# A change to a kernel

A Trainium2 kernel in Tile. Each change is traced through the code before it is run; then its result is given, and at the end why.

## The inputs

From the reference program:

~~~python
D_MODEL = 1024
BATCH = 1
SEQ = 512
DEPTH = 1
PLE_DIM = 256
MLA_HEADS = 8
MLA_NOPE_DIM = 64
MLA_ROPE_DIM = 32
MLA_V_DIM = 64
Q_LORA_RANK = 384
KV_LORA_RANK = 256
SB_HEADS = 8
SB_HEAD_DIM = 64
MLA_WIDTH = MLA_HEADS * MLA_V_DIM
SB_WIDTH = SB_HEADS * SB_HEAD_DIM
MIX_WIDTH = MLA_WIDTH + SB_WIDTH
IN_SPLITS = (Q_LORA_RANK,
             Q_LORA_RANK + KV_LORA_RANK,
             Q_LORA_RANK + KV_LORA_RANK + MLA_ROPE_DIM,
             Q_LORA_RANK + KV_LORA_RANK + MLA_ROPE_DIM + SB_WIDTH,
             Q_LORA_RANK + KV_LORA_RANK + MLA_ROPE_DIM + 2 * SB_WIDTH)
IN_COLS = Q_LORA_RANK + KV_LORA_RANK + MLA_ROPE_DIM + 3 * SB_WIDTH
ROPE_THETA = 10000.0
Q_BLOCK = 128
N_EXPERTS = 32
TOP_K = 4
D_FF = 1024
SWIGLU_LIMIT = 7.0
SWIGLU_ALPHA = 1.702
EXPERT_BLOCK = 128
RMS_EPS = 1e-6
MAX_POS_OFFSET = 4096
kernel_name = "hybrid_mla_stickbreak_moe_ple"
_drawn_inputs = setup_inputs
def setup_inputs(seed: int = 0) -> dict:
    key = jax.random.key(seed)
    ks = jax.random.split(key, 24)
    def nrm(k, shape, scale):
        return jax.random.normal(k, shape, jnp.float32) * scale
    def gain(k, shape):
        return 1.0 + 0.05 * jax.random.normal(k, shape, jnp.float32)
    offsets = jax.random.randint(ks[2], (BATCH, 1), 0, MAX_POS_OFFSET, dtype=jnp.int32)
    positions = offsets + jnp.arange(SEQ, dtype=jnp.int32)[None, :]
    return {
        'x': nrm(ks[0], (BATCH, SEQ, D_MODEL), 1.0),
        'p': nrm(ks[1], (DEPTH, BATCH, SEQ, PLE_DIM), 1.0),
        'positions': positions,
        'w_in': nrm(ks[3], (DEPTH, D_MODEL, IN_COLS), D_MODEL ** -0.5),
        'g_attn': gain(ks[4], (DEPTH, D_MODEL)),
        'g_cq': gain(ks[5], (DEPTH, Q_LORA_RANK)),
        'w_uq': nrm(ks[6], (DEPTH, Q_LORA_RANK, MLA_HEADS * (MLA_NOPE_DIM + MLA_ROPE_DIM)), Q_LORA_RANK ** -0.5),
        'g_ckv': gain(ks[7], (DEPTH, KV_LORA_RANK)),
        'w_ukv': nrm(ks[8], (DEPTH, KV_LORA_RANK, MLA_HEADS * (MLA_NOPE_DIM + MLA_V_DIM)), KV_LORA_RANK ** -0.5),
        'g_out_mla': gain(ks[9], (DEPTH, MLA_WIDTH)),
        'g_out_sb': gain(ks[10], (DEPTH, SB_WIDTH)),
        'w_o': nrm(ks[11], (DEPTH, MIX_WIDTH, D_MODEL), MIX_WIDTH ** -0.5),
        'g_moe': gain(ks[12], (DEPTH, D_MODEL)),
        'w_router': nrm(ks[13], (DEPTH, D_MODEL, N_EXPERTS), D_MODEL ** -0.5),
        'b_router': nrm(ks[14], (DEPTH, N_EXPERTS), 0.01),
        'w_gu': nrm(ks[15], (DEPTH, N_EXPERTS, D_MODEL, 2 * D_FF), D_MODEL ** -0.5),
        'b_gu': nrm(ks[16], (DEPTH, N_EXPERTS, 2 * D_FF), 0.01),
        'w_dn': nrm(ks[17], (DEPTH, N_EXPERTS, D_FF, D_MODEL), D_FF ** -0.5),
        'b_dn': nrm(ks[18], (DEPTH, N_EXPERTS, D_MODEL), 0.01),
        'g_ple': gain(ks[19], (DEPTH, D_MODEL)),
        'w_ple_gate': nrm(ks[20], (DEPTH, D_MODEL, D_MODEL), D_MODEL ** -0.5),
        'w_ple_proj': nrm(ks[21], (DEPTH, PLE_DIM, D_MODEL), PLE_DIM ** -0.5),
        'g_final': gain(ks[22], (D_MODEL,)),
    }
def setup_inputs(seed=0):
    import zlib
    import numpy as np
    out = dict(_drawn_inputs(seed))
    spreads = {}
    factors = {'b_router': 2.859, 'b_gu': 8.0, 'b_dn': 8.0, 'g_ple': 8.0}
    for name, (base, spread) in spreads.items():
        noise = np.random.default_rng([zlib.crc32(name.encode()), seed]).standard_normal(out[name].shape)
        drawn = base * np.exp(spread * noise) if base else spread * noise
        out[name] = __import__('jax').numpy.asarray(drawn.astype(out[name].dtype))
    for name, factor in factors.items():
        out[name] = (out[name] * factor).astype(out[name].dtype)
    return out
~~~

## The kernel

This version passes the check below. Parts that the changes do not touch are left out, as marked.

~~~python
import math
from contextlib import ExitStack
import concourse.bass as bass
import concourse.tile as tile
from concourse import mybir
from concourse.bass import ds
from concourse._compat import with_exitstack
F32 = mybir.dt.float32
F16 = mybir.dt.float16
BF16 = mybir.dt.bfloat16
I32 = mybir.dt.int32
U32 = mybir.dt.uint32
# ... lines 13 to 16 left out
P = 128
D = 1024
SEQ = 512
NT = SEQ // P
KD = D // P
NE = 32
# ... lines 23 to 28 left out
CAPS = [128, 128] + [128] * 4 + [112] * 2 + [96] * 4 + [80] * 6 + [72] * 2 + [64] * 12
MAXBLK = 48
SHIFT = 1200
RUNS = [0, 1]
for _i in range(15):
    RUNS += [2 + _i, 31 - _i]
@with_exitstack
def hybrid_layer(ctx: ExitStack, tc: tile.TileContext, x, p, positions, w_in, g_attn, g_cq, w_uq, g_ckv,
                 w_ukv, g_out_mla, g_out_sb, w_o, g_moe, w_router, b_router, w_gu, b_gu, w_dn, b_dn,
                 g_ple, w_ple_gate, w_ple_proj, g_final, out):
    nc = tc.nc
    V, A, G, PE, SY = nc.vector, nc.scalar, nc.gpsimd, nc.tensor, nc.sync
    def bc(ap, n):
        return ap.to_broadcast(n)
    x, out = x[0], out[0]
    p = p[0, 0]
    w_in, w_uq, w_ukv, w_o = w_in[0], w_uq[0], w_ukv[0], w_o[0]
    w_gu, b_gu, w_dn, b_dn = w_gu[0], b_gu[0], w_dn[0], b_dn[0]
    cst = ctx.enter_context(tc.tile_pool(name="cst", bufs=1))
# ... lines 48 to 53 stand in the diff
    T16 = 6
    ap_ = att.enter_context(tc.tile_pool(name="att", bufs=1, reuse_waits="tile"))
    po = att.enter_context(tc.tile_pool(name="po", bufs=2, space=PSUM, reuse_waits="tile"))
    pz = att.enter_context(tc.tile_pool(name="pz", bufs=2, space=PSUM, reuse_waits="tile"))
    pm = att.enter_context(tc.tile_pool(name="pm", bufs=2, space=PSUM, reuse_waits="tile"))
    def tmp32():
        return ap_.tile([P, 512], F32, name="t32", tag="t32", bufs=6)
    def load(name, ap, kk, n, eng=None, pool=None):
        r = (pool or rawp).tile([P, 4096], F32, name="raw", tag="raw")
        v = r[:, :kk * n].rearrange("p (k n) -> p k n", k=kk)
        if ap is not None:
            (eng or SY).dma_start(v, ap)
        return v
    def split_pieces(v, n):
        t = hlp.tile([P, 2, 4096], F16, name="whl", tag="raw")
        hv, lv = (t[:, q].rearrange("p (k n) -> p k n", k=v.shape[1]) for q in range(2))
        w = v.shape[2] // n
        for m in range(n):
            q = slice(m * w, (m + 1) * w)
# ... lines 73 to 75 left out
    def split(v, scales=None, pool=None):
        kk, n = v.shape[1], v.shape[2]
        t = (pool or hlp).tile([P, 2, 4096], F16, name="whl", tag="raw")
        hv, lv = (t[:, q, :kk * n].rearrange("p (k n) -> p k n", k=kk) for q in range(2))
        if scales is None:
            for k in range(0, kk, -(-kk // 2)):
                q = slice(k, min(kk, k + -(-kk // 2)))
                A.activation(hv[:, q], v[:, q], AF.Copy, scale=SW)
                V.scalar_tensor_tensor(lv[:, q], v[:, q], SW, hv[:, q], op0=OP.mult, op1=OP.subtract)
        else:
            for k in range(kk):
                A.activation(hv[:, k], v[:, k], AF.Copy, scale=scales[:, k:k + 1])
                V.scalar_tensor_tensor(lv[:, k], v[:, k], scales[:, k:k + 1], hv[:, k], op0=OP.mult,
                                       op1=OP.subtract)
        return hv, lv
    def kview(ap):
        return ap.rearrange("(k p) f -> p k f", p=P)
    acc = cst.tile([P, NT, D], F32, name="acc")
    xv = x.rearrange("(i p) d -> p i d", p=P)
    for i in range(NT):
        SY.dma_start(acc[:, i], xv[:, i])
    wiv = kview(w_in)
    r_qs = load("qs", None, KD, 512)
    for m in range(4):
        SY.dma_start(r_qs[:, :, m * P:(m + 1) * P], wiv[:, :, 672 + m * P:672 + (m + 1) * P])
    posi = ap_.tile([NT, 2 * P], I32, name="posi", tag="t16h", bufs=T16)[:, :P]
    A.dma_start(posi, positions[0].rearrange("(i p) -> i p", p=P))
    t_ = tmp32()
    rows, jp, posr = t_[:48, :P], t_[:, P:2 * P], t_[:NT, 2 * P:3 * P]
    r0 = 0
    gcol = {}
    for name, g in (("attn", g_attn), ("cq", g_cq), ("ckv", g_ckv), ("om", g_out_mla), ("os", g_out_sb),
                    ("moe", g_moe), ("ple", g_ple)):
# ... lines 109 to 117 left out
    identb = ap_.tile([P, P], BF16, name="identb")
    V.tensor_copy(identb, identf)
    cmask = ap_.tile([P, P], BF16, name="cmask")
    V.tensor_scalar(cmask, jp, 0.0, NEG, op0=OP.is_gt, op1=OP.mult)
    smask = ap_.tile([P, P], BF16, name="smask")
    V.tensor_scalar(smask, jp, 0.0, NEG, op0=OP.is_le, op1=OP.mult)
    ntri = ap_.tile([P, P], F16, name="ntri")
# ... lines 125 to 129 left out
    before = cst.tile([P, P], F16, name="before")
    V.tensor_scalar(before, jp, 0.0, None, op0=OP.is_gt)
    slots = cst.tile([P, P], F16, name="slots")
    G.iota(slots, pattern=[[1, P]], base=-SHIFT, channel_multiplier=0, allow_small_or_imprecise_dtypes=True)
# ... lines 134 to 139 left out
    freq = ap_.tile([P, 16], F32, name="freq")
# ... lines 141 to 144 left out
    def rstd_of(ss, n, mul=1.0, name="rs"):
        w = ss.shape[1]
        r = small.tile([P, w], F32, name=name, bufs=4)
# ... lines 148 to 175 left out
    post = small.tile([P, NT], F32, name="post")
    V.tensor_copy(post, pps[:, :NT])
    t_ = tmp32()
    ang, nrd = (t_[:, q * 64:(q + 1) * 64].rearrange("p (i f) -> p i f", i=NT) for q in range(2))
# ... lines 180 to 190 left out
    sin_t = ap_.tile([P, NT, 16], F32, name="sin_t")
# ... lines 192 to 194 left out
    cos_t = ap_.tile([P, NT, 16], F32, name="cos_t")
    sin_i = A.activation(cos_t, ang, AF.Sin)
    junk = cst.tile([P, D], BF16, name="junk")
    epsc = cst.tile([P, 1], F32, name="epsc")
    V.memset(epsc, EPS)
    xs2 = [s8p.tile([P, 2, D], F32, name="xs", tag="s8") for _ in range(2)]
    xs = [xs2[i // 2][:, i % 2] for i in range(NT)]
    for i in range(NT):
        ss = small.tile([P, 1], F32, name="ss", bufs=4)
        A.activation(junk, acc[:, i], AF.Square, accum_out=ss)
        sq_ = A.activation(ss, ss, AF.Sqrt, scale=1.0 / D, bias=epsc)
        r = small.tile([P, 1], F32, name="rx", bufs=4)
        V.reciprocal(r, ss)
        V.tensor_scalar(xs[i], acc[:, i], r, None, op0=OP.mult)
    pl_ = A.preload_act_table_set("natural_log_exp_and_others")
# ... lines 210 to 217 stand in the diff
            PE.transpose(ps[:, i * P:(i + 1) * P], xs[i][:, k * P:(k + 1) * P], identf)
        hl(uTh[:, k], uTl[:, k], ps, gc("attn")[:, k:k + 1])
    sqh = s8p.tile([P, 8, SEQ], F16, name="sqh", tag="s8")
    sql = s8p.tile([P, 8, SEQ], F16, name="sql", tag="s8")
    def sb_unit(w, off, m, scale):
        ps = mmp()
        for k in range(KD):
            mm3(ps, w[0][:, k, m * P:(m + 1) * P], w[1][:, k, m * P:(m + 1) * P], uTh[:, k], uTl[:, k],
                k == 0, k == KD - 1)
        hl(sqh[:, off + m], sql[:, off + m], ps, scale / S)
    def tok_proj(ps, ah, al, w, c0, c1):
        kk = w[0].shape[1]
        for k in range(kk):
# ... lines 231 to 252 stand in the diff
        V.tensor_scalar(cs[:, :n], cs[:, :n], r, None, op0=OP.mult)
        if nr:
            V.tensor_scalar(kr[:, i], ps[:, n:n + nr], 1.0 / S, None, op0=OP.mult)
            rope(kr[:, i:i + 1], i, 1)
        def rest():
            tp = ptp()
            for k in range(n // P):
                PE.transpose(tp[:, k * P:(k + 1) * P], cs[:, k * P:(k + 1) * P], identf)
            hl(tk(th, i), tk(tl, i), tp[:, :n].rearrange("p (k t) -> p k t", t=P), SX)
        return rest
# ... lines 263 to 269 stand in the diff
        V.tensor_tensor(t2, x1, sb, op=OP.mult)
        V.tensor_tensor(x1, x1, cb, op=OP.mult)
        V.tensor_tensor(x2, x2, cb, op=OP.mult)
        V.tensor_tensor(x1, x1, t1, op=OP.subtract)
        V.tensor_tensor(x2, x2, t2, op=OP.add)
    wrt = ap_.tile([P, KD, NE], F32, name="wrt")
    SY.dma_start(wrt, kview(w_router[0]))
    brt = ap_.tile([P, NE], F32, name="brt")
    SY.dma_start(brt, b_router.to_broadcast([P, NE]))
    rmoe = ap_.tile([P, NT], F32, name="rmoe")
    M16 = rm.tile([P, NT, NE], F16, name="M16")
# ... lines 281 to 287 stand in the diff
    st256 = rm.tile([64, 2], F16, name="st256")
    def router_w():
        V.tensor_scalar(erow, slotf[:96, :NE].rearrange("p (o e) -> p o e", o=1).to_broadcast([96, 3, NE]), -1.0, 31.0,
                        op0=OP.mult, op1=OP.add)
        V.tensor_scalar(erow[:, :, 0:1], erow[:, :, 0:1], 200000.0, None, op0=OP.add)
        V.tensor_scalar(erow[:, :, 1:2], erow[:, :, 1:2], 100000.0, None, op0=OP.add)
        t96 = tmp32()[:96, :96]
        V.tensor_tensor(t96, erow.rearrange("p a e -> p (a e)"), identf[:96, :96], op=OP.mult)
        V.tensor_reduce(ecol, t96, axis=AX.X, op=OP.add)
        V.memset(permbd, 0.0)
        V.tensor_tensor(st256, identf[:64, 0:2], identf[:64, 32:34], op=OP.add)
        V.tensor_scalar(st256, st256, SW, None, op0=OP.mult)
        V.tensor_tensor(wrt, wrt, gc("moe").rearrange("p (k o) -> p k o", o=1).to_broadcast([P, KD, NE]), op=OP.mult)
        V.tensor_scalar(brt, brt, SX, None, op0=OP.mult)
    def bias_l():
        later["bgr"] = load("bgu", None, 1, 2 * D)[:, 0]
        for q in range(2):
            SY.dma_start(later["bgr"][q * 32:(q + 1) * 32], b_gu)
    def bias_w():
        b = later["bgr"]
        for c in range(0, 2 * D, 512):
            t = ap_.tile([P, 512], F16, name="bth", tag="t16h", bufs=T16)[32:64]
            A.activation(btab[0:32, c:c + 512], b[0:32, c:c + 512], AF.Copy, scale=SX)
            A.activation(t, b[32:64, c:c + 512], AF.Copy, scale=SX)
            V.scalar_tensor_tensor(btab[32:64, c:c + 512], b[32:64, c:c + 512], SX, t, op0=OP.mult, op1=OP.subtract)
    wq = {}
    vmh = ap_.tile([P, NT, 512], F16, name="vmh")
    vml = ap_.tile([P, NT, 512], F16, name="vml")
    kT = {}
    def head_transposes(t, th, tl):
        for g in range(2):
            ps = ptp()
            for h in range(4):
                PE.transpose(ps[:96, h * P:(h + 1) * P], t[:, g * 4 + h], identf)
            hl(th[:, g * 4:(g + 1) * 4], tl[:, g * 4:(g + 1) * 4],
# ... lines 323 to 330 stand in the diff
            ps = mmp()
            tok_proj(ps, tk(ckh, i), tk(ckl, i), wq["kv"], hg * 512, (hg + 1) * 512)
            v = ps.rearrange("p (h c) -> p h c", h=4)
            A.activation(t[:, hg * 4:(hg + 1) * 4, :64], v[:, :, :64], AF.Copy, scale=1.0 / S)
            vh = vmh[:, i, hg * 256:(hg + 1) * 256].rearrange("p (h c) -> p h c", h=4)
# ... lines 336 to 342 stand in the diff
            ps = mmp()
            tok_proj(ps[:, :384], tk(cqh, i), tk(cql, i), wq["q"], hg * 384, (hg + 1) * 384)
            A.activation(t[:, hg * 4:(hg + 1) * 4], ps[:, :384].rearrange("p (h c) -> p h c", h=4), AF.Copy,
                         scale=1.0 / S)
        rope(t[:, :, 64:], i, 8)
        later["q", i] = lambda: head_transposes(t, tk(qT[0][:96], i), tk(qT[1][:96], i))
    def tmp16():
        return (ap_.tile([P, 512], F16, name="t16h", tag="t16h", bufs=T16),
                ap_.tile([P, 512], F16, name="t16l", tag="t16l", bufs=T16))
    def sb_stages(i, hs, o):
        w = len(hs) * (i + 1) * P
        q_ = slice(i * P, (i + 1) * P)
        st = {}
        def blk(t, n, j):
# ... lines 357 to 381 left out
        def sums():
            for n in range(len(hs)):
                for j in range(i + 1):
                    for jj in range(j, i + 1):
                        for s_ in st["s"]:
                            PE.matmul(blk(st["z"], n, j), ntri if jj == j else nones, blk(s_, n, jj), start=False,
# ... lines 388 to 395 left out
        def pv():
            ah, al = st["a"]
            for n, h in enumerate(hs):
                for j in range(i + 1):
                    mm3(o()[:, h], blk(ah, n, j), blk(al, n, j), vsh[:, j, h * 64:(h + 1) * 64],
                        vsl[:, j, h * 64:(h + 1) * 64], j == 0, j == i)
        return scores, soft, sums, probs, pv
    mla_scale = 96 ** -0.5
    def mla_stages(i, hs, o, rsum):
# ... lines 405 to 407 left out
        def scores():
            qh, ql = (tk(t_, i) for t_ in qT)
            ps = pz.tile([P, 512], F32, name="s", tag="s")
            for m, h in enumerate(hs):
                r = ps[:, m * n:(m + 1) * n]
                mm3(r, qh[:96, h], ql[:96, h], kT[0][:96, h, :n], kT[1][:96, h, :n], True, False)
                PE.matmul(r[:, n - P:], identb, cmask, start=False, stop=True, skip_group_check=True)
            st["s"] = ps
        def soft():
            ps = st["s"]
            mx = small.tile([P, 4], F32, name="mx", bufs=4)
# ... lines 419 to 429 left out
        def parts():
# ... lines 431 to 439 left out
        return scores, soft, transposes, parts, pv
# ... lines 441 to 446 left out
    dense = []
    def fill(ns):
        while dense and ns > 0:
            c, f = dense.pop(0)
# ... lines 451 to 457 left out
    def rsum_of(i):
        if i not in rs_t:
            rs_t[i] = small.tile([P, 8], F32, name="rsum", bufs=3)
        return rs_t[i]
    def group_out(i, g):
        ps = acco.pop((i, g))
        o = ap_.tile([P, 512], F32, name="o", tag="qkt", bufs=2)
        if g == 0:
            rsum = rs_t.pop(i)
            rr = small.tile([P, 8], F32, name="rr")
            V.tensor_scalar(rsum, rsum, 1024.0 * SX, None, op0=OP.mult)
            V.reciprocal(rr, rsum)
            V.tensor_tensor(o.rearrange("p (h d) -> p h d", h=8), ps,
                            rr.rearrange("p (h o) -> p h o", o=1).to_broadcast([P, 8, 64]), op=OP.mult)
        else:
            A.activation(o, ps.rearrange("p h d -> p (h d)"), AF.Copy, scale=1.0 / (1024.0 * SX))
        ss = small.tile([P, 1], F32, name="sso", bufs=4)
# ... lines 475 to 477 left out
        def rest():
            if i not in mT:
                mT[i] = (ap_.tile([P, KD, P], F16, name="mTh", tag="m2", bufs=2),
                         ap_.tile([P, KD, P], F16, name="mTl", tag="m2", bufs=2))
# ... lines 482 to 492 left out
    def route_a(i):
        ss = small.tile([P, 1], F32, name="ssm", bufs=4)
        A.activation(junk, acc[:, i], AF.Square, accum_out=ss)
        G.tensor_scalar(rmoe[:, i:i + 1], ss, 1.0 / D, EPS, op0=OP.mult, op1=OP.add)
        G.tensor_tensor(rmoe[:, i:i + 1], rmoe[:, i:i + 1], mhalf[:, :1], op=OP.pow)
        hT = []
        for q in range(2):
# ... lines 500 to 504 left out
                V.tensor_copy(t, tp)
            else:
                A.activation(t, tp, AF.Copy)
            hT.append(t)
        later["h", i] = hT
    def route_b(i):
        hT = later.pop(("h", i))
        ps = mmp()
        for k in range(KD):
            PE.matmul(ps[:, :NE], hT[k // 4][:, (k % 4) * P:(k % 4 + 1) * P], wrt[:, k], start=k == 0, stop=k == KD - 1)
        lg = small.tile([P, NE], F32, name="lg")
        V.scalar_tensor_tensor(lg, ps[:, :NE], rmoe[:, i:i + 1], brt, op0=OP.mult, op1=OP.add)
        t8 = small.tile([P, 8], F32, name="t8v")
        i8 = small.tile([P, 8], U32, name="i8v")
        V.max(t8, lg)
# ... lines 520 to 526 stand in the diff
            V.tensor_reduce(M16[:, i], eq.rearrange("p k e -> p e k"), axis=AX.X, op=OP.add)
        for ii in range(NT - 1, i - 1, -1):
            PE.matmul(ps[:, NE:2 * NE], before if ii == i else onesm, M16[:, ii], start=ii == NT - 1, stop=ii == i)
        V.scalar_tensor_tensor(posf[:, i], M16[:, i], -float(SHIFT), ps[:, NE:2 * NE], op0=OP.mult, op1=OP.add)
        def gates():
            nmx = small.tile([P, 1], F32, name="nmx")
            V.tensor_scalar(nmx, t8[:, 0:1], -1.0 / SX, None, op0=OP.mult)
            ex = small.tile([P, NE], F32, name="ex")
            A.activation(ex, lg, AF.Exp, scale=1.0 / SX, bias=nmx)
            V.tensor_tensor(ex, ex, M16[:, i], op=OP.mult)
            gs = small.tile([P, 1], F32, name="gs")
            V.tensor_reduce(gs, ex, axis=AX.X, op=OP.add)
            V.reciprocal(gs, gs)
            V.tensor_scalar(gs, gs, SX, None, op0=OP.mult)
            hl(X3[:, i, 0], X3[:, i, 1], ex, gs)
        return gates
    def u_parts(i, q):
        c = slice(q * 512, (q + 1) * 512)
        un = tmp32()
        V.scalar_tensor_tensor(un, acc[:, i, c], rmoe[:, i:i + 1], gmb[:, c], op0=OP.mult, op1=OP.mult)
        hl(uhl[0][:, i, c], uhl[1][:, i, c], un, SX)
    def run_units(us, ns):
        n = len(us)
        for k in range(n + 2):
            now = us[k] if k < n else []
            prev = us[k - 1] if 0 < k <= n else []
            old = us[k - 2] if k >= 2 else []
            for u in prev:
                u[2]()
            for u in now:
                u[0]()
            for u in prev:
                u[3]()
            for u in now:
                u[1]()
# ... lines 562 to 567 stand in the diff
        else:
            gu = w_gu[ds(reg, 1)].rearrange("o d f -> (o d) f")
            dn = w_dn[ds(reg, 1)].rearrange("o d f -> (o d) f")
        gv, dv = kview(gu), kview(dn)
        r = []
        for q in (0, 2, 1, 3):
            r.append(lambda pool=None, q=q: load("gu", gv[:, :, q * 512:(q + 1) * 512], KD, 512, pool=pool))
        for q in range(2):
            r.append(lambda pool=None, q=q: load("dn", dv[:, q * 4:(q + 1) * 4], 4, D, pool=pool))
        return r
    loaders = {}
    wpv = kview(w_ple_gate[0])
    loaders["t"] = [lambda pool: load("pj", kview(w_ple_proj[0]), 2, D, pool=pool),
                    lambda pool: load("g0", wpv[:, :, :512], KD, 512, pool=pool),
                    lambda pool: load("g1", wpv[:, :, 512:], KD, 512, pool=pool)]
    def load_chunk(s_, q):
        if s_ not in loaders:
            reg = s_ if s_ < 2 else SY.value_load(order[0:1, s_:s_ + 1], min_val=0, max_val=NE - 1)
            loaders[s_] = chunk_loads(reg)
        return loaders[s_][q](pool=raw2 if nld % 4 >= 2 else rawp)
    jobs = [(s_, q) for s_ in RUNS for q in range(6)] + [("t", q) for q in range(3)]
    raws, parts = {}, {}
# ... lines 590 to 601 stand in the diff
        sb_unit(w_qs, 0, m, 0.5)
    w_ks = split(r_ks)
    r_vs = load("vs", wiv[:, :, 1696:2208], KD, 512)
    for m in range(4):
        sb_unit(w_ks, 4, m, 0.25)
    w_vs = split(r_vs)
    r_cq = load("cq", wiv[:, :, 0:384], KD, 384)
    for i in range(NT):
# ... lines 610 to 616 stand in the diff
        later["w"] = split(r_ckv)
        later["r_uq"] = load("uq", kview(w_uq), 3, 768)
    def uq_w():
        wq["kv"] = split(later["r_ukv"], gc("ckv", gw))
        wq["q"] = split(later["r_uq"], gc("cq", gw))
    def ukv_l():
        later["r_ukv"] = load("ukv", kview(w_ukv), 2, 1024)
    for i in range(NT):
        dense.append((3900, lambda i=i: c_first(i, w_cq, 384, 0, cqh, cql)))
        if i == 1:
            dense.append((0, ckv_w))
        if i:
            dense.append((200, lambda i=i: later[i - 1, 384]()))
    dense.append((0, ukv_l))
    for i in range(NT):
        dense.append((2900, lambda i=i: c_first(i, later["w"], 256, 32, ckh, ckl)))
        dense.append((200, (lambda i=i: later[i - 1, 256]()) if i else (lambda: later[3, 384]())))
        if i == 0:
            dense.append((0, uq_w))
    dense.append((200, lambda: later[3, 256]()))
    for i in range(NT):
        dense.append((2600, lambda i=i: kv_unit(i)))
        dense.append((400, lambda i=i: later["k", i]()))
    dense.append((2900, lambda: q_unit(3)))
    dense.append((400, lambda: later["q", 3]()))
    def sb_units(i):
        return [sb_stages(i, hs, lambda: acc_o(i, 1)) for hs in units(i)]
    def mla_units(i):
        return [mla_stages(i, hs, lambda: acc_o(i, 0), lambda: rsum_of(i)) for hs in units(i)]
    def zipped(a, b):
        n = max(len(a), len(b))
        r = []
        for k in range(n):
            r.append(a[k * len(a) // n:(k + 1) * len(a) // n] + b[k * len(b) // n:(k + 1) * len(b) // n])
        return r
    def wo_split(n):
        wq["o", n] = split(later["r_wo", n], gw[:, gcol["om"][0]:gcol["om"][0] + 8])
    run_units([[u] for u in sb_units(3)], 6200)
# ... lines 655 to 660 stand in the diff
    dense.append((0, lambda: wo_load(1)))
    for i in (2, 1, 0):
        dense.append((2900, lambda i=i: q_unit(i)))
        dense.append((400, lambda i=i: later["q", i]()))
    dense.append((0, router_w))
    rest = [group_out(3, 1)]
    run_units(zipped(mla_units(3), sb_units(2)), 1300)
    fill(1e9)
    def route(i):
        later["g", i] = route_b(i)
    for i in (3, 2, 1, 0):
        rest.append(group_out(i, 0))
        if i == 3:
            dense.append((0, lambda: wo_split(0)))
# ... lines 675 to 686 stand in the diff
            dense.append((5200, lambda i=i, n=n: wo_unit(i, n)))
            if i == 0:
                dense.append((0, lambda n=n: u_parts(1, n)))
        dense.append((1700, lambda i=i: route_a(i)))
        dense.append((1000, lambda i=i: route(i)))
        if i:
            dense.append((0, lambda i=i: later["g", i]()))
            rest = [group_out(i - 1, 1)]
            us = zipped(mla_units(i - 1), sb_units(i - 2) if i > 1 else [])
            run_units(us, 11000 / (len(us) + 2))
    fill(1e9)
    for q in range(2):
        u_parts(0, q)
# ... lines 700 to 707 stand in the diff
    pg_ = moe.enter_context(tc.tile_pool(name="pg", bufs=2, space=PSUM, reuse_waits="tile"))
    uh, ul = uhl
    issue(RUN)
    def pg(name="pg"):
        return pg_.tile([P, 512], F32, name=name, tag="pg")
    slots2 = mk.tile([P, P], F16, name="slots2")
    G.iota(slots2.rearrange("p (a s) -> p a s", a=2), pattern=[[0, 2], [1, 64]], base=-SHIFT, channel_multiplier=0,
           allow_small_or_imprecise_dtypes=True)
    XT = mk.tile([96, NT, P], F16, name="XT")
    XS = mk.tile([P, NT, 3, NE], F16, name="XS")
    XP = mk.tile([P, NT, NE], F32, name="XP")
    perm256 = mk.tile([64, NE], F16, name="perm256")
    perm1 = mk.tile([96, NE], F16, name="perm1")
    eid = mk.tile([NE, 2], F16, name="eid")
    srt = mk.tile([P, 2, NE], F32, name="srt")
    def sort_rank():
        M3 = mk.tile([P, NT, 3, NE], F16, name="M3")
        V.tensor_copy(M3, M16.rearrange("p i (o e) -> p i o e", o=1).to_broadcast([P, NT, 3, NE]))
# ... lines 726 to 738 left out
        rank = mk.tile([96, 1], F32, name="rank")
        V.tensor_scalar(gtm, krow, kcol, None, op0=OP.is_gt)
        V.tensor_reduce(rank, gtm, axis=AX.X, op=OP.add)
        V.tensor_scalar(perm1, slotf[:96, :NE], rank, None, op0=OP.is_equal)
        V.tensor_scalar(perm256, slotf[:64, :NE], rank[:64], SW, op0=OP.is_equal, op1=OP.mult)
        for a in range(3):
            V.tensor_copy(permbd[a * 32:(a + 1) * 32, a], perm1[a * 32:(a + 1) * 32])
        V.tensor_copy(X3[:, :, 2], posf)
    def sort_cols():
        xps = pg_.tile([P, 1024], F16, name="xps", tag="pg")
        for i in range(NT):
            PE.transpose(xps[:96, i * P:(i + 1) * P], X3[:, i].rearrange("p a e -> p (a e)"), ident)
        V.tensor_copy(XT.rearrange("q i t -> q (i t)"), xps[:96, :SEQ])
        sps = pg()
# ... lines 753 to 758 stand in the diff
        for i in range(NT):
            PE.matmul(xs_ps[:, i * 96:(i + 1) * 96], XT[:, i], permbd.rearrange("q a s -> q (a s)"), start=True,
                      stop=True)
        V.tensor_copy(XS.rearrange("p i a s -> p (i a s)"), xs_ps[:, :NT * 96])
        V.tensor_copy(XP, xs_ps[:, :NT * 96].rearrange("p (i a s) -> p i a s", i=NT, a=3)[:, :, 2])
    tot = mk.tile([1, 1], I32, name="tot")
    binfo = mk.tile([P, 3], F32, name="binfo")
    bstart = mk.tile([P, MAXBLK], F32, name="bstart")
    bint = mk.tile([1, 2, MAXBLK], I32, name="bint")
    def over_blocks():
        caps = mk.tile([P, NE], F32, name="caps")
        s0 = 0
        while s0 < NE:
            s1 = s0
            while s1 < NE and CAPS[s1] == CAPS[s0]:
                s1 += 1
            G.memset(caps[:, s0:s1], float(CAPS[s0]))
# ... lines 776 to 803 left out
    def over_rows():
        bps = pg()
        for a in range(3):
            PE.transpose(bps[:, a * P:(a + 1) * P], binfo[:, a:a + 1].to_broadcast([P, P]), identf)
# ... lines 808 to 811 left out
    for n in range(2):
        for q in range(2):
            SY.dma_start(bdr[n][q * 32:(q + 1) * 32], b_dn[:, n * 512:(n + 1) * 512])
    bdh, bdl = (mp.tile([P, D], F16, name="bd", tag="yl", bufs=4)[:64] for _ in range(2))
# ... lines 816 to 818 left out
    def bias_down(tiles):
        for i in tiles:
            for n in range(2):
                ps = pg()
                for q, b_ in enumerate((bdh, bdl)):
                    PE.matmul(ps, XT[:64, i], b_[:, n * 512:(n + 1) * 512], start=q == 0, stop=q == 1)
                V.scalar_tensor_tensor(acc[:, i, n * 512:(n + 1) * 512], ps, 1.0 / S,
                                       acc[:, i, n * 512:(n + 1) * 512], op0=OP.mult, op1=OP.add)
# ... lines 827 to 832 left out
    def gather(oh, gate, c, dup, parts=True):
        cc = 2 * c if dup else c
        if parts:
            xT = mp.tile([P, 2, KD, P], F16, name="xT", tag="xT", bufs=2)
        else:
            xT = mp.tile([P, KD, P], F32, name="xTf", tag="xT", bufs=2)
        for n in range(2 if parts else 1):
            us = (uhl[n],) if parts else uhl
            for q in range(2):
# ... lines 842 to 847 left out
                A.activation((xT[:, n] if parts else xT)[:, q * 4:(q + 1) * 4, :c],
                             ps[:, :4 * c].rearrange("p (k c) -> p k c", k=4), AF.Copy, scale=1.0 if parts else SW)
# ... lines 850 to 859 left out
        ohT = mp.tile([P, SEQ], F16, name="ohT", bufs=4)
        A.activation(ohT[:cc], tp[:cc, :SEQ], AF.Copy)
        return xT, gcl, ohT
    def up_half(wg, wl_, xT, brow, j, c):
        hs = []
        for off, get in ((0, wg), (D, wl_)):
            w = get()
            ps = ph_.tile([P, 512], F32, name="hps", tag="ph")
            for m in range(4):
                o = ps[:, m * c:(m + 1) * c]
                col = off + j * 512 + m * P
                PE.matmul(o, btab[:, col:col + P], brow.to_broadcast([64, c]), start=True, stop=False)
                f = slice(m * P, (m + 1) * P)
                for k in range(KD):
                    if not isinstance(w, tuple):
                        PE.matmul(o, w[:, k, f], xT[:, k, :c], start=False, stop=k == KD - 1)
# ... lines 876 to 879 left out
                    PE.matmul(o, wlo, xT[:, 0, k, :c], start=False, stop=k == KD - 1)
            hs.append(ps[:, :4 * c])
# ... lines 882 to 900 left out
    def down(y, act, raw, w, j, c, last):
        for m in range(4):
            for n in range(2):
                first, end = j == 0 and m == 0, last and m == 3
                cols = slice(n * 512, (n + 1) * 512)
                if w is None:
                    PE.matmul(y[n][:c], act[:, m], raw[:, m, cols], start=first, stop=end, skip_group_check=True)
# ... lines 908 to 915 left out
    def y_out(y, gcl, c):
        yh = mp.tile([P, D], F16, name="yh", tag="yh", bufs=4)
        yl = mp.tile([P, D], F16, name="yl", tag="yl", bufs=4)
        for n in range(2):
            s_ = slice(n * 512, (n + 1) * 512)
            A.activation(yh[:c, s_], y[n][:c], AF.Copy, scale=gcl[:c])
            V.scalar_tensor_tensor(yl[:c, s_], y[n][:c], gcl[:c], yh[:c, s_], op0=OP.mult, op1=OP.subtract)
        return yh, yl
    def combine(group):
        for i in range(NT):
            for n in range(2):
                ps = pg()
                last = len(group) - 1
                for e, (yh, yl, ohT, c) in enumerate(group):
# ... lines 930 to 934 left out
    def overflow():
        nover = nc.values_load(tot[0:1, 0:1], min_val=0, max_val=MAXBLK)
        with tc.For_i(0, nover, 1) as b:
            lds = chunk_loads(SY.value_load(bint[0:1, 1, ds(b, 1)], min_val=0, max_val=NE - 1))
            rp = V.value_load(bint[0:1, 0, ds(b, 1)], min_val=0, max_val=NE - 1)
            xc = mp.tile([P, NT, 1], F32, name="xc")
            V.tensor_copy(xc, XP[:, :, ds(rp, 1)])
            st = mp.tile([P, 1], F32, name="st")
            V.tensor_copy(st, bstart[:, ds(b, 1)])
            V.tensor_scalar(xc, xc, st, None, op0=OP.subtract)
            gt = mp.tile([P, NT, 2], F16, name="gt")
            for q in range(2):
                V.tensor_copy(gt[:, :, q:q + 1], XS[:, :, q, ds(rp, 1)])
            br = mp.tile([64, 1], F16, name="br")
            V.tensor_copy(br, perm256[:, ds(rp, 1)])
            xT, gcl, ohT = gather(onehots(lambda i: xc[:, i], P, False), lambda i: gt[:, i], P, False, parts=False)
            acts = [up_half(lambda: lds[2 * j](pool=hl2), lambda: lds[2 * j + 1](pool=hl2), xT, br, j, P)
                    for j in range(2)]
            y = [py_.tile([P, 512], F32, name="y", tag="py") for _ in range(2)]
# ... lines 954 to 974 stand in the diff
        oh = onehots(lambda i: pos[:, i, s_:s_ + 1], c, c <= 64)
        if between is not None:
            between()
        X_ = X3 if s_ < 2 else XS
        return gather(oh, lambda i: X_[:, i, 0:2, s_], c, c <= 64)
    def at(ns_, k):
# ... lines 981 to 990 stand in the diff
        cc = 2 * c if c <= 64 else c
        xT, gcl, ohT = nxt
        brow = st256[:, s_:s_ + 1] if s_ < 2 else perm256[:, s_:s_ + 1]
        acts = []
        for j in range(2):
            acts.append(up_half(lambda: take(s_, 2 * j), lambda: take(s_, 2 * j + 1), xT, brow, j, c))
            at(ns_, j + 1)
        if ns_ + 1 < NE:
            nxt = prep(RUNS[ns_ + 1])
        y = [py_.tile([P, 512], F32, name="y", tag="py") for _ in range(2)]
        for j in range(2):
            w = take(s_, 4 + j)
            raw = raws.pop((s_, 4 + j))
            down(y, acts[j] if w is None else act_split(acts[j], c), raw, w, j, c, j == 1)
        at(ns_, 3)
        group.append(y_out(y, gcl, cc) + (ohT, cc))
# ... lines 1007 to 1015 stand in the diff
    def tps_(name="tp"):
        return pt_.tile([P, 512], F32, name=name, tag="tp")
    pin = tp_.tile([P, NT, 256], F32, name="pin")
    A.dma_start(pin, p.rearrange("(i p) d -> p i d", p=P))
    gfb = tp_.tile([P, D], F32, name="gfb")
    A.dma_start(gfb, g_final.rearrange("(o d) -> o d", o=1).to_broadcast([P, D]))
    pTh = tp_.tile([P, 2, SEQ], F16, name="pTh")
    pTl = tp_.tile([P, 2, SEQ], F16, name="pTl")
    for k in range(2):
        ps = tps_()
        for i in range(NT):
            PE.transpose(ps[:, i * P:(i + 1) * P], pin[:, i, k * P:(k + 1) * P], identf)
        hl(pTh[:, k], pTl[:, k], ps, SX)
    wp = take("t", 0)
    pp_ = tp_.tile([P, NT, D], F32, name="pp")
# ... lines 1031 to 1035 left out
    w_g = [take("t", 1), take("t", 2)]
    hs_ = tp_.tile([P, NT, D], F32, name="hs")
    for i in range(NT):
        ss = small.tile([P, 1], F32, name="ss", bufs=4)
        A.activation(junk, acc[:, i], AF.Square, accum_out=ss)
        r = rstd_of(ss, D)
        V.tensor_scalar(hs_[:, i], acc[:, i], r, None, op0=OP.mult)
    gTh = s8p.tile([P, KD, SEQ], F16, name="gTh", tag="s8")
    gTl = s8p.tile([P, KD, SEQ], F16, name="gTl", tag="s8")
    for k in range(KD):
# ... lines 1046 to 1050 left out
    for i in range(NT):
# ... lines 1052 to 1058 left out
        ss = small.tile([P, 1], F32, name="ssf", bufs=4)
        A.activation(junk, acc[:, i], AF.Square, accum_out=ss)
        r = rstd_of(ss, D)
        V.scalar_tensor_tensor(acc[:, i], acc[:, i], r, gfb, op0=OP.mult, op1=OP.mult)
        SY.dma_start(ov[:, i], acc[:, i])
_INS = ['x', 'p', 'positions', 'w_in', 'g_attn', 'g_cq', 'w_uq', 'g_ckv', 'w_ukv', 'g_out_mla', 'g_out_sb', 'w_o',
        'g_moe', 'w_router', 'b_router', 'w_gu', 'b_gu', 'w_dn', 'b_dn', 'g_ple', 'w_ple_gate', 'w_ple_proj',
        'g_final']
_OUTS = [((1, 512, 1024), 'float32')]
def kernel(**inputs):
# ... lines 1069 to 1075 left out
    for name in _INS:
        a = _np.ascontiguousarray(inputs[name])
        arrays[f"in_{name}_dram"] = a
        args.append(nc.dram_tensor(f"in_{name}_dram", a.shape, _mybir.dt.from_np(a.dtype), kind="ExternalInput").ap())
    for i, (shape, dtype) in enumerate(_OUTS):
        dt = _mybir.dt.from_np(_np.dtype(dtype))
        args.append(nc.dram_tensor(f"out_{i}_dram", shape, dt, kind="ExternalOutput").ap())
# ... lines 1083 to 1087 left out
~~~

## The check

Each version is built for the chip and then run in the instruction-level simulator with its race detector on. The run must end, and the outputs must be finite and agree with the reference within bounds. A version can fail by a data race, a semaphore race, a deadlock, NaN or inf, wrong values, a read of memory that it has not written, or a refusal by the build. The simulator fills memory that was never written with NaN and refuses most reads of bytes that still belong to an earlier tile. Tile gives a tile its slot at its first write; tiles of one tag take their slots in the order in which the code first writes them, while other ready work may be reordered; a deadlock over slots is found when the kernel is built.

## Change 1, to the kernel above

~~~diff
--- before.py
+++ after.py
@@ -48,6 +48,8 @@
     rawp = ctx.enter_context(tc.tile_pool(name="rawp", bufs=2))
     hlp = ctx.enter_context(tc.tile_pool(name="hlp", bufs=2))
     small = ctx.enter_context(tc.tile_pool(name="small", bufs=2))
+    raw2 = ctx.enter_context(tc.tile_pool(name="raw2", bufs=2, reuse_waits="tile"))
+    hl2 = ctx.enter_context(tc.tile_pool(name="hl2", bufs=1, reuse_waits="tile"))
     s8p = ctx.enter_context(tc.tile_pool(name="s8p", bufs=2, reuse_waits="tile"))
     rm = ctx.enter_context(tc.tile_pool(name="rm", bufs=1, reuse_waits="tile"))
     att = ExitStack()
@@ -210,8 +212,8 @@
     for dep in (sq_, sin_i):
         tc.add_manual_dep(pl_.ins, dep.ins.name, mybir.DependencyInfo(mybir.DependencyClass.NoSync,
                           mybir.DependencyReason.DATA), reason="table order")
-    uTh = ap_.tile([P, KD, SEQ], F16, name="uTh", tag="t8", bufs=2)
-    uTl = ap_.tile([P, KD, SEQ], F16, name="uTl", tag="t8", bufs=2)
+    t_ = raw2.tile([P, 2, KD, SEQ], F16, name="uT", tag="raw")
+    uTh, uTl = t_[:, 0], t_[:, 1]
     for k in range(KD):
         ps = mmp("xtp")
         for i in range(NT):
@@ -231,22 +233,23 @@
             mm3(ps, ah[:, k], al[:, k], w[0][:, k, c0:c1], w[1][:, k, c0:c1], k == 0, k == kk - 1)
     def tk(t, i):
         return t[:, :, i * P:(i + 1) * P]
-    vsh = ap_.tile([P, NT, 512], F16, name="vsh", tag="vs", bufs=2)
-    vsl = ap_.tile([P, NT, 512], F16, name="vsl", tag="vs", bufs=2)
+    t_ = raw2.tile([P, 16, 512], F16, name="vscq", tag="raw")
+    vsh, vsl, cqh, cql = t_[:, :4], t_[:, 4:8], t_[:, 8:11], t_[:, 11:14]
     def vs_unit(i, w):
         ps = mmp()
         tok_proj(ps, tk(uTh, i), tk(uTl, i), w, 0, 512)
         hl(vsh[:, i], vsl[:, i], ps, SX / S)
-    cqh = ap_.tile([P, 3, SEQ], F16, name="cqh")
-    cql = ap_.tile([P, 3, SEQ], F16, name="cql")
     ckh = ap_.tile([P, 2, SEQ], F16, name="ckh", tag="m2", bufs=2)
     ckl = ap_.tile([P, 2, SEQ], F16, name="ckl", tag="m2", bufs=2)
     kr = ap_.tile([P, NT, 32], F32, name="kr")
+    cs3 = ap_.tile([P, 3, 384], F32, name="cs", tag="cs")
+    ncs = [0]
     def c_unit(i, w, n, nr, th, tl):
         ps = mmp()
         tok_proj(ps[:, :n + nr], tk(uTh, i), tk(uTl, i), w, 0, n + nr)
         ss = small.tile([P, 1], F32, name="ssc", bufs=4)
-        cs = ap_.tile([P, 384], F32, name="cs", tag="cs", bufs=3)
+        cs = cs3[:, ncs[0] % 3]
+        ncs[0] += 1
         A.activation(cs[:, :n], ps[:, :n], AF.Copy, scale=1.0 / S)
         A.activation(junk[:, :n], ps[:, :n], AF.Square, scale=1.0 / S, accum_out=ss)
         r = rstd_of(ss, n)
@@ -263,7 +266,7 @@
     def rope(x12, i, h):
         cb = cos_t[:, i:i + 1].to_broadcast([P, h, 16])
         sb = sin_t[:, i:i + 1].to_broadcast([P, h, 16])
-        t = small.tile([P, 2, 8, 16], F32, name="rt")
+        t = small.tile([P, 2, 8, 16], F32, name="rt", tag="rt", bufs=1)
         x1, x2 = x12[:, :, :16], x12[:, :, 16:]
         t1, t2 = t[:, 0, :h], t[:, 1, :h]
         V.tensor_tensor(t1, x2, sb, op=OP.mult)
@@ -281,7 +284,7 @@
     posf = rm.tile([P, NT, NE], F32, name="posm")
     X3 = rm.tile([P, NT, 3, NE], F16, name="X3")
     btab = rm.tile([64, 2 * D], F16, name="btab")
-    uhl, gmb = [], None
+    uhl = []
     erow = rm.tile([96, 3, NE], F32, name="erow")
     ecol = rm.tile([96, 1], F32, name="ecol")
     permbd = rm.tile([96, 3, NE], F16, name="permbd")
@@ -323,8 +326,8 @@
                ps[:96].rearrange("p (h t) -> p h t", h=4), SX)
     def kv_unit(i):
         if i == 0:
-            kT[0] = ap_.tile([P, 8, SEQ], F16, name="kTh", tag="t8", bufs=2)
-            kT[1] = ap_.tile([P, 8, SEQ], F16, name="kTl", tag="t8", bufs=2)
+            t_ = raw2.tile([P, 2, 8, SEQ], F16, name="kT", tag="raw")
+            kT[0], kT[1] = t_[:, 0], t_[:, 1]
         t = ap_.tile([P, 8, 96], F32, name="kt", tag="qkt", bufs=2)
         V.tensor_copy(t[:, :, 64:], kr[:, i:i + 1].to_broadcast([P, 8, 32]))
         for hg in range(2):
@@ -336,7 +339,8 @@
             vl = vml[:, i, hg * 256:(hg + 1) * 256].rearrange("p (h c) -> p h c", h=4)
             hl(vh, vl, v[:, :, 64:], SX / S)
         later["k", i] = lambda: head_transposes(t, tk(kT[0][:96], i), tk(kT[1][:96], i))
-    qT = [ap_.tile([P, 8, SEQ], F16, name=n_) for n_ in ("qTh", "qTl")]
+    t_ = hl2.tile([P, 2, 8, SEQ], F16, name="qT", tag="raw")
+    qT = [t_[:, 0], t_[:, 1]]
     def q_unit(i):
         t = ap_.tile([P, 8, 96], F32, name="qt", tag="qkt", bufs=2)
         for hg in range(2):
@@ -520,7 +524,7 @@
         V.max_index(i8, t8, lg)
         idf = small.tile([P, 4], F32, name="idf")
         V.tensor_copy(idf, i8[:, :4])
-        eq = small.tile([P, 4, NE], F32, name="eq", bufs=1)
+        eq = small.tile([P, 4, 2 * NE], F32, name="eq", tag="rt", bufs=1)[:, :, :NE]
         V.tensor_tensor(eq, slotf[:, :NE].rearrange("p (o e) -> p o e", o=1).to_broadcast([P, 4, NE]),
                         idf.rearrange("p (k o) -> p k o", o=1).to_broadcast([P, 4, NE]), op=OP.is_equal)
         with nc.allow_low_precision(reason="zeros and one 1"):
@@ -562,6 +566,7 @@
             fill(ns)
             for u in old:
                 u[4]()
+    later = {}
     def chunk_loads(reg):
         if isinstance(reg, int):
             gu, dn = w_gu[reg], w_dn[reg]
@@ -590,12 +595,26 @@
     nld, nsp, nhl = 0, 0, 0
     RUN, AHEAD = 4, 2
     order = rm.tile([1, NE], I32, name="order")
-    raw2 = None
     def issue(upto):
         nonlocal nld
-        while nld < min(upto, len(jobs)):
+        while nld < min(upto, len(jobs)) and (jobs[nld][0] in (0, 1) or "order" in later):
             raws[jobs[nld]] = load_chunk(*jobs[nld])
             nld += 1
+    NATIVE = [c < 128 for c in CAPS]
+    def advance(upto):
+        nonlocal nsp, nhl
+        while nsp <= min(upto, len(jobs) - 1):
+            issue(nsp + RUN)
+            j = jobs[nsp]
+            if j[1] == 5 and NATIVE[j[0]]:
+                parts[j] = None
+            else:
+                parts[j] = split(raws[j], pool=hlp if nhl % 3 else hl2)
+                nhl += 1
+            nsp += 1
+    def take(s_, q):
+        advance(jobs.index((s_, q)) + AHEAD)
+        return parts.pop((s_, q))
     w_qs = split_pieces(r_qs, 4)
     r_ks = load("ks", wiv[:, :, 1184:1696], KD, 512)
     for m in range(4):
@@ -610,7 +629,6 @@
         vs_unit(i, w_vs)
     w_cq = split(r_cq)
     r_ckv = load("ckv", wiv[:, :, 384:672], KD, 288)
-    later = {}
     def c_first(i, w, n, nr, th, tl):
         later[i, n] = c_unit(i, w, n, nr, th, tl)
     def ckv_w():
@@ -655,6 +673,8 @@
     fill(1e9)
     def wo_load(n):
         later["r_wo", n] = load("wo%d" % n, kview(w_o)[:, :, n * 512:(n + 1) * 512], KD, 512)
+    gmb = ap_.tile([P, 1152], F32, name="gmb", tag="cs")
+    SY.dma_start(gmb[:, :D], g_moe[0:1].to_broadcast([P, D]))
     bias_l()
     wo_load(0)
     dense.append((0, bias_w))
@@ -675,12 +695,13 @@
             dense.append((0, lambda: wo_split(1)))
             dense.append((0, lambda: issue(2)))
         if i == 1:
-            gmb = ap_.tile([P, D], F32, name="gmb", tag="vs", bufs=2)
-            SY.dma_start(gmb, g_moe[0:1].to_broadcast([P, D]))
+            dense.append((0, lambda: issue(3)))
             uhl += [s8p.tile([P, NT, D], F16, name=n_, tag="s8") for n_ in ("uh", "ul")]
             for ii in (3, 2):
                 for q in range(2):
                     dense.append((300, lambda ii=ii, q=q: u_parts(ii, q)))
+        if i == 0:
+            dense.append((0, lambda: advance(0)))
         for f in rest:
             dense.append((250, f))
         for n in range(2):
@@ -700,8 +721,6 @@
     later["g", 0]()
     att.close()
     moe = ExitStack()
-    raw2 = ctx.enter_context(tc.tile_pool(name="raw2", bufs=2, reuse_waits="tile"))
-    hl2 = ctx.enter_context(tc.tile_pool(name="hl2", bufs=1, reuse_waits="tile"))
     mp = mk = moe.enter_context(tc.tile_pool(name="moe", bufs=1, reuse_waits="tile"))
     ph_ = moe.enter_context(tc.tile_pool(name="ph", bufs=4, space=PSUM, reuse_waits="tile"))
     py_ = moe.enter_context(tc.tile_pool(name="py", bufs=2, space=PSUM, reuse_waits="tile"))
@@ -753,6 +772,7 @@
         PE.matmul(sps[:, 0:NE], eid[:, 0:1].to_broadcast([NE, P]), perm1[:NE], start=True, stop=True)
         PE.matmul(sps[:, NE:2 * NE], eid[:, 1:2].to_broadcast([NE, P]), perm1[:NE], start=True, stop=True)
         V.tensor_copy(order, sps[0:1, :NE])
+        later["order"] = True
         V.tensor_copy(srt.rearrange("p a s -> p (a s)"), sps[:, :2 * NE])
     def sort_perm():
         xs_ps = pg()
@@ -954,21 +974,6 @@
             for j in range(2):
                 down(y, acts[j], lds[4 + j](pool=hl2), None, j, P, j == 1)
             combine([y_out(y, gcl, P) + (ohT, P)])
-    NATIVE = [c < 128 for c in CAPS]
-    def advance(upto):
-        nonlocal nsp, nhl
-        while nsp <= min(upto, len(jobs) - 1):
-            issue(nsp + RUN)
-            j = jobs[nsp]
-            if j[1] == 5 and NATIVE[j[0]]:
-                parts[j] = None
-            else:
-                parts[j] = split(raws[j], pool=hl2 if nhl % 3 == 2 else hlp)
-                nhl += 1
-            nsp += 1
-    def take(s_, q):
-        advance(jobs.index((s_, q)) + AHEAD)
-        return parts.pop((s_, q))
     def prep(s_, between=None):
         c = CAPS[s_]
         pos = posf if s_ < 2 else XP
@@ -981,10 +986,9 @@
         for f in extra.pop((ns_, k), ()):
             f()
     extra = {(0, 0): [sort_rank], (0, 1): [sort_cols], (0, 2): [sort_perm, bias_parts],
-             (0, 3): [over_blocks], (1, 0): [over_rows, lambda: bias_down((0, 1))], (1, 1): [lambda: bias_down((2, 3))],
-             (1, 4): [overflow]}
-    group = []
-    nxt = prep(0, lambda: advance(0))
+             (0, 3): [over_blocks], (1, 0): [over_rows, lambda: bias_down((0, 1))], (1, 1): [lambda: bias_down((2, 3))]}
+    group, over_done = [], False
+    nxt = prep(0, lambda: advance(1))
     at(0, 0)
     for ns_, s_ in enumerate(RUNS):
         c = CAPS[s_]
@@ -1007,9 +1011,11 @@
         if len(group) == 2:
             combine(group)
             group = []
-        at(ns_, 4)
         at(ns_ + 1, 0)
-    assert not extra
+        if not over_done and ns_ > 1 and nhl % 3 == 0:
+            overflow()
+            over_done = True
+    assert over_done and not extra
     moe.close()
     tp_ = ctx.enter_context(tc.tile_pool(name="tail", bufs=1, reuse_waits="tile"))
     pt_ = ctx.enter_context(tc.tile_pool(name="pt", bufs=4, space=PSUM, reuse_waits="tile"))
~~~

### Trace

1. The hunks, in order.
 - `raw2` (bufs=2) and `hl2` (bufs=1) open early on `ctx`.
 - uTh/uTl become halves of one `raw2` tile.
 - vsh, vsl, cqh, cql become slices of a second `raw2` tile; `cs` becomes one [P,3,384] tile rotated by `ncs`.
 - `rt` drops to bufs=1.
 - The `gmb` initial None goes.
 - kT moves to `raw2`.
 - qT moves to `hl2`.
 - `eq` shares tag `rt`.
 - `later` is created earlier.
 - `issue` gets an order guard; `advance`/`take` move up, and the `hl2` turn becomes `nhl % 3 == 0`.
 - The old `later` goes.
 - `gmb` takes tag `cs`.
 - `issue(3)` and `advance(0)` enter `dense`.
 - The late pool openings go.
 - `later["order"]` is set in `sort_cols`.
 - The old `advance`/`take` go.
 - `extra` loses (1,4), and prep runs `advance(1)`.
 - `overflow()` runs once, when `ns_ > 1 and nhl % 3 == 0`.

2. Tile sizes in tag `raw`. uT: 2·8·512·2 = 16384 bytes per partition; vscq: 16·512·2 = 16384; kT and qT: 16384; `load`: 4096·4 = 16384; `split`: 2·4096·2 = 16384. All match, and the views keep their old shapes: `t_[:, 8:11]` is [P,3,512], as cqh was. Rows 14 and 15 of vscq are neither written nor read by any printed line.

3. Space in the attention phase. Added: 3·16384 = 49152. Removed from `ap_`: t8 16384, vs 8192, cqh/cql 6144, qT 16384, together 47104. `cs` stays 3·1536 = 4608, and gmb at 1152·4 = 4608 fits that slot. In `small`, rt loses 1024 and eq loses 512. Net +512 bytes there, and −1536 in the MoE phase. The total cannot be formed because many `cst` tiles are left out. A growth of 512 bytes leaves a small doubt on the build only.

4. Slots of `raw2` in first-write order: uT, vscq, kT, job 2, job 3. Could kT be written while uT is still wanted? uT's last readers are `sb_unit`, `vs_unit` and `c_unit`; the last is `c_first(3, later["w"], 256, ...)`, queued in `dense` before every `kv_unit(i)`. kT's first write follows in emission, so its slot wait is on earlier work only.

5. Does `issue(3)` take vscq's slot too soon? `load_chunk` reads `nld % 4` before the increment: jobs 0 and 1 go to rawp, 2 and 3 to raw2. `issue(3)` is appended in the i == 1 trip. vsh's last reader is `sb_units(0)`, run in the i == 2 trip as `sb_units(i - 2)`, with pv emitted by k = n+1 of `run_units`. cqh's last reader is `q_unit(0)`, drained by `fill(1e9)` before the loop. Both precede, so job 2 waits only for emitted work. kT is still used by `mla_units(0)` in that trip, but job 2 needs one slot and vscq's is free.

6. Job 3 comes from `advance(0)`, appended at i == 0: `issue(0 + 4)` loads job 3 into kT's slot. `mla_units(0)` ran at the end of the i == 1 trip, so kT's readers are all emitted. The same call splits job 0 with nhl = 0, hence into `hl2`, where qT lies. qT's last reader is the scores stage of `mla_units(0)`, also emitted. Jobs 0 to 3 belong to s = 0, so `reg` is an int and the unwritten `order` is not read.

7. Names. `nld, nsp, nhl`, `jobs`, `raws`, `parts` and `RUN, AHEAD` stand before `issue`; `split` is earlier; `raw2` and `hl2` are bound at the top. `later` exists before `issue` tests it. `NATIVE[j[0]]` is reached only for j[1] == 5, and "t" jobs have q < 3, so no string index. `gmb` is a local bound before any `u_parts` runs, and its DMA writes columns 0 to 1023, the only ones read.

8. `cs` rotation: units go cq0..cq3, ck0..ck3 on indices 0,1,2,0,1,2,0,1. cq3 reuses index 0; `later[0, 384]()` was queued after cq1. ck0 reuses 1 after cq1's rest, queued behind cq2. ck1 reuses 2 after cq2's rest. ck2 reuses 0 after cq3's rest, which follows ck0. Program order is right throughout, and Tile records the write-after-read between the PE transpose and the ScalarE copy. gmb's first write follows a `fill(1e9)`, when all `rest` calls are emitted, so the single `cs` slot can be released.

9. `rt` with one slot: rope's six operations end before its caller goes on, and `route_b` uses eq completely within itself. eq is [P,4,64] sliced to 32 columns; tensor_tensor writes all of [P,4,32] and the reduce reads those with e outer. Element counts agree; the operands are fp32 SBUF on VectorE. Closed.

10. Three split slots, two in hlp and one in hl2. At prep, `advance(1)` loads job 4 into rawp and splits job 1 to hlp (nhl 1). `take(0,0)` splits job 2 to hlp. `take(0,1)` splits job 3 (nhl 3) into hl2, which needs part 0. In `up_half` the first `get()` is followed by its matmuls before the second `get()`, so part 0's readers are emitted. Generally a split n at job a is made in take(a−2), while split n−3 is of job a−3 or earlier, already consumed. Native jobs do not raise nhl, so the three slots still alternate among actual splits.
 A native raw N holds its slot until `down`, and load N+4 may wait for it; that matmul needs earlier loads and splits only, so there is no cycle.

11. Order guard. The first job with a register is index 12. It is asked for by `issue(13)` at nsp = 9, in take of index 7, (1,1). `sort_cols` ran at (0,1), so the key is set and the VectorE copy to `order` precedes `value_load` in the code. The guard never leaves `raws[j]` missing.

12. Overflow loads use hl2 inside the loop, so hl2 must hold no live part there. Splits after each ns: ns 0: jobs 0..7, nhl 8; ns 1: 14; ns 2 (s=2, cap 128): 20; ns 3 (s=31, native): 25; ns 4 (s=3): 31; ns 5 (s=30, native): 36. 36 % 3 = 0, so overflow runs at ns 5. The live splits are 34 and 35 (jobs 36, 37), remainders 1 and 2, both in hlp. Split 33 is job 34, (30,4), consumed by the first `down`. hl2 is free, so the loop's loads wait on nothing that follows it.

13. Other state at that point. The group of two was combined at ns 5 and is empty. `nxt` holds one of two xT slots and one ohT, and the loop takes one more of each. `tot`, `bint`, XP and XS were made by ns 1. Job 41 still uses a register loaded before the loop; at the former ns 1 place job 17 would have too, and the loop body does not reassign that value in printed lines. `over_done` is True and `extra` is emptied, so the assert holds.

14. Tail: `take("t", 0)` caps at the last job; t0, t1, t2 are three consecutive splits in distinct slots, and raw2/hl2 live on `ctx`, so `moe.close()` leaves them.

15. No fault is found. The riskiest new access is the overflow loop's use of the single hl2 slot; `nhl % 3 == 0` closes it, with 36 at ns 5. Next is job 2 over vscq, closed by `sb_units(i - 2)` ending before the i == 1 trip. The remaining doubt is the unprinted SBUF total with its 512-byte growth. The forecast is a pass.

Verdict before the run: it passes the check (chance of passing: 85 in 100).

### Result

The version passed the check.

## Why change 1 passed

A near version deadlocked:

~~~text
DeadlockException: Deadlock detected!
Tile whl_7194 (needed by I-7195, InstActivation from kernel.py::85) is waiting for a slot of tag 'raw' of pool 'hlp' (bufs=2); all of that tag's slots are held by whl_6606, whl_7077.
Tile raw_6843 (needed by I-6713, BassTileLoopBlock from kernel.py::957) is waiting for a slot of tag 'raw' (without tag= or offset=, a tile's tag is its name) of pool 'hl2' (bufs=1); all of that tag's slots are held by whl_6632.
If the tiles on a line above must be live at the same time, raise bufs= for their tag or give some of them another tag.
  line 1088, in kernel: with _tile.TileContext(nc) as tc:
~~~

From that version to this one:

~~~diff
--- before.py
+++ after.py
@@ -54,5 +54,5 @@
     rm = ctx.enter_context(tc.tile_pool(name="rm", bufs=1, reuse_waits="tile"))
     att = ExitStack()
-    T16 = 5
+    T16 = 6
     ap_ = att.enter_context(tc.tile_pool(name="att", bufs=1, reuse_waits="tile"))
     po = att.enter_context(tc.tile_pool(name="po", bufs=2, space=PSUM, reuse_waits="tile"))
@@ -267,5 +267,5 @@
         cb = cos_t[:, i:i + 1].to_broadcast([P, h, 16])
         sb = sin_t[:, i:i + 1].to_broadcast([P, h, 16])
-        t = small.tile([P, 2, 8, 16], F32, name="rt")
+        t = small.tile([P, 2, 8, 16], F32, name="rt", tag="rt", bufs=1)
         x1, x2 = x12[:, :, :16], x12[:, :, 16:]
         t1, t2 = t[:, 0, :h], t[:, 1, :h]
@@ -525,5 +525,5 @@
         idf = small.tile([P, 4], F32, name="idf")
         V.tensor_copy(idf, i8[:, :4])
-        eq = small.tile([P, 4, NE], F32, name="eq", bufs=1)
+        eq = small.tile([P, 4, 2 * NE], F32, name="eq", tag="rt", bufs=1)[:, :, :NE]
         V.tensor_tensor(eq, slotf[:, :NE].rearrange("p (o e) -> p o e", o=1).to_broadcast([P, 4, NE]),
                         idf.rearrange("p (k o) -> p k o", o=1).to_broadcast([P, 4, NE]), op=OP.is_equal)
@@ -987,7 +987,6 @@
             f()
     extra = {(0, 0): [sort_rank], (0, 1): [sort_cols], (0, 2): [sort_perm, bias_parts],
-             (0, 3): [over_blocks], (1, 0): [over_rows, lambda: bias_down((0, 1))], (1, 1): [lambda: bias_down((2, 3))],
-             (3, 4): [overflow]}
-    group = []
+             (0, 3): [over_blocks], (1, 0): [over_rows, lambda: bias_down((0, 1))], (1, 1): [lambda: bias_down((2, 3))]}
+    group, over_done = [], False
     nxt = prep(0, lambda: advance(1))
     at(0, 0)
@@ -1013,7 +1012,9 @@
             combine(group)
             group = []
-        at(ns_, 4)
         at(ns_ + 1, 0)
-    assert not extra
+        if not over_done and ns_ > 1 and nhl % 3 == 0:
+            overflow()
+            over_done = True
+    assert over_done and not extra
     moe.close()
     tp_ = ctx.enter_context(tc.tile_pool(name="tail", bufs=1, reuse_waits="tile"))
~~~

The place most likely to break is `overflow()`. Inside `tc.For_i` every weight load takes `hl2`, which has one slot, and Tile schedules the loop as a unit. `hl2` must therefore hold no split whose reader is emitted after the loop.

`advance` runs `AHEAD = 2` jobs ahead, so the last two splits can be live when an expert ends. `pool=hlp if nhl % 3 else hl2` puts every split whose count is a multiple of three in `hl2`. With `nhl % 3 == 0` at the call, the last two have remainders 1 and 2, so both are in `hlp`. The counts after ns 2, 3, 4 and 5 are 20, 25, 31 and 36, so the loop is emitted at ns 5.

The near version called it from `(3, 4): [overflow]`, at count 25. The last two splits were 23 in `hlp` and 24 in `hl2`. Split 24 is job 25, (3,1), read only after the loop. The message says the `BassTileLoopBlock` waits for `hl2`, held by whl_6632, likely that split. The wait for whl_7194 in `hlp` likely sits behind the stalled loop. The rule on slots comes from the message; the counts come from the code.

On a chip. No chip run of this version is shown, and a pass in the simulator leaves that open.

The trace in hindsight. The forecast was right. Step 12 decided it: its counts 8, 14, 20, 25, 31, 36 recount exactly, as do splits 34 and 35 being jobs 36 and 37, and split 33 being job 34. Steps 3, 8, 10, 11 and 13 also recount: 49152 against 47104 less 1536 gives +512, and issue(13) falls at nsp = 9. No step that bears on the result is false; step 9 calls the operands fp32, but `M16`, the output of its reduce, is F16.

Step 3 left the SBUF total open, since many `cst` tiles are left out; the build settles that it fits. Step 10's order of matmuls in `up_half` and step 5's view of the attention readers rest partly on left-out lines. The trace did not try count 25 as an overflow place; the near version's run shows it.

To carry over. When a Tile loop takes a one-slot pool that a run-ahead rotation also uses, count the rotation at the point of emission and check that no split read after the loop holds that slot.
